# A change to a kernel

A Trainium2 kernel in Tile. Each change is traced through the code before it is run; then its result is given, and at the end why.

## The inputs

From the reference program:

~~~python
D_MODEL = 1024
BATCH = 1
SEQ = 256
DEPTH = 1
MIX_WIDTH = D_MODEL
ATT_HEADS = 8
ATT_HEAD_DIM = 64
ATT_W = ATT_HEADS * ATT_HEAD_DIM
ROPE_DIM = ATT_HEAD_DIM // 4
ROPE_THETA = 500000.0
MOBA_BLOCK = 256
MOBA_TOPK = 3
Q_BLOCK = 64
MLSTM_HEADS = 4
MLSTM_QK_DIM = 64
MLSTM_V_DIM = 128
ML_QK_W = MLSTM_HEADS * MLSTM_QK_DIM
ML_V_W = MLSTM_HEADS * MLSTM_V_DIM
MLSTM_CHUNK = 64
D_FF = 4 * D_MODEL
EPS = 1e-6
IN_SPLITS = (ATT_W, ATT_W, ATT_W, ML_QK_W, ML_QK_W, ML_V_W, ML_V_W, MLSTM_HEADS, MLSTM_HEADS)
IN_WIDTH = 3 * ATT_W + 2 * ML_QK_W + 2 * ML_V_W + 2 * MLSTM_HEADS
DEPTH_2 = 2
ATTN_HEADS = 4
HEAD_DIM = 64
ATTN_W = ATTN_HEADS * 2 * HEAD_DIM
ROT_DIM = HEAD_DIM // 4
Q_BLOCK_2 = 128
CONV_W = 512
CONV_K = 31
D_FF_2 = ((int(math.ceil(8 * D_MODEL / 3)) + 255) // 256) * 256
N_BRANCH = 2
Q_OFF = 0
K_OFF = Q_OFF + ATTN_W
V_OFF = K_OFF + ATTN_W
C_OFF = V_OFF + ATTN_W
G_OFF = C_OFF + 2 * CONV_W
N_IN = G_OFF + N_BRANCH * D_MODEL
N_MOD = 6
def setup_inputs(seed=0):
    out = dict(first_inputs(seed))
    for name, value in second_inputs(seed + 1).items():
        if name != "x":
            out[name + "_2"] = value
    return out
def setup_inputs(seed=0):
    import zlib
    import numpy as np
    out = dict(_drawn_inputs(seed))
    spreads = {}
    factors = {'b_igate': 28.357,
     'g_mlstm_out': 3.505,
     'g_mix_post': 3.405,
     'g_mlp_pre': 4.018,
     'g_mlp_post': 4.231,
     'ada_b_2': 3.423,
     'norm1_g_2': 8.0,
     'lambda_q1_2': 6.925,
     'lambda_k1_2': 5.012,
     'subln_g_2': 38.71,
     'dw_conv_b_2': 25.402,
     'conv_ln_g_2': 45.947,
     'conv_ln_b_2': 43.769,
     'norm2_g_2': 8.0,
     'final_g_2': 32.152,
     'lambda_q2_2': 2.698}
    for name, (base, spread) in spreads.items():
        noise = np.random.default_rng([zlib.crc32(name.encode()), seed]).standard_normal(out[name].shape)
        drawn = base * np.exp(spread * noise) if base else spread * noise
        out[name] = __import__('jax').numpy.asarray(drawn.astype(out[name].dtype))
    for name, factor in factors.items():
        out[name] = (out[name] * factor).astype(out[name].dtype)
    return out
~~~

## The kernel

This version passes the check below. Parts that the changes do not touch are left out, as marked.

~~~python
import math
from collections import deque
from contextlib import ExitStack
import numpy as np
import concourse.bass as bass
import concourse.tile as tile
from concourse import mybir
from concourse._compat import with_exitstack
FT = mybir.dt.float32
FR = mybir.dt.float32r
I32 = mybir.dt.int32
AF = mybir.ActivationFunctionType
OP = mybir.AluOpType
PSUM = bass.MemoryType.PSUM
D = 1024
S = 256
KC = D // 128
NL = 2
FF1 = 4096
FF2 = 2816
THETA = 500000.0
NEG = -1e30
HB, RB, XB = 9, 8, 4
SLACK = 2
HOLD0, HOLDZ, HOLDF = 8, 8, 7
CAP = 6
POOL = 0.75
QKV_TAPS, QKV_POOL = 6, 1.0
GATE_TAPS, GATE_POOL = 4, 1.0
LN_POOL = 0.75
ADA = ((6, 10, 2), (22, 43, 19), (64, 69, 1), (80, 104, 22), (138, 151, 4))
LAG = 3
PRE1, PRE2 = 3, 2
UPC, GAC = (3, 1), (3, 2)
TAIL = 5
ST = (1, 1, 4, 1)
EARLY, CHAIN, TWO = 1, 3, 0
GATES = 3
LN = (1, 2, 2)
SIG = (1, 2)
FDEL, ZDEL = 2, 3
RED, ROWD = 5, 8
ATT = (0, 1, 2, 4, 5, 6, 7)
COLS1 = dict(aq=(0, 512), ak=(512, 512), av=(1024, 512), mq=(1536, 256), mk=(1792, 256), mv=(2048, 512),
             mo=(2560, 512))
ORDER1 = ("av", "mq", "mk", "mv", "mo")
LAM0 = [0.8 - 0.6 * math.exp(-0.3 * l) for l in range(NL)]
@with_exitstack
def tile_hybrid_then_diff(ctx: ExitStack, tc: tile.TileContext, I, out: bass.AP):
    nc = tc.nc
    V, A, G, T = nc.vector, nc.scalar, nc.gpsimd, nc.tensor
    cst = ctx.enter_context(tc.tile_pool(name="cst", bufs=1))
    wp = ctx.enter_context(tc.tile_pool(name="wp", bufs=1))
    sb = ctx.enter_context(tc.tile_pool(name="sb", bufs=1))
    pp = ctx.enter_context(tc.tile_pool(name="pp", bufs=1, space=PSUM))
    ctx.enter_context(tc.manual_schedule())
    def acc_tile():
        return pp.tile([128, 512], FT, name="bank", bufs=8)
    ps_tile = acc_tile
    def sc_tile():
        return sb.tile([128, 512], FT, name="sc", bufs=3)
    def st_tile():
        return sb.tile([128, 8], FT, name="st", bufs=12)
    def xn_tile(shape=(128, 1024)):
        return sb.tile(list(shape), FT, name="xn", bufs=2)
    def row_tile(src, off=0, n=1024, name="row"):
        t = sb.tile([128, 1024], FT, name=name)
        nc.sync.dma_start(t[:, :n], bass.AP(tensor=src.tensor, offset=src.offset + off, ap=[[0, 128], [1, n]]))
        return t
    plan = []
    def w_rows(w, r0, tag):
        plan.append((tag, w[r0:r0 + 256, :].rearrange("(k p) n -> p k n", p=128), "r"))
    def w_cols(w, c0, n, tag, part=None, kind="k"):
        v = w[:, c0:c0 + n].rearrange("(k p) n -> p k n", p=128)
        plan.append((tag, v if part is None else v[:, 4 * part:4 * part + 4, :], kind))
    def w_block(w, c0, tag):
        for u in range(2):
            w_cols(w, c0, 512, tag, u)
    def w_pair(*specs):
        for u in range(2):
            for w, c0, tag in specs:
                w_cols(w, c0, 512, tag, u)
    def ada_units(layer):
        aw = I["ada_w_2"][layer]
        for vec in range(6):
            for n in range(2):
                for u in range(2):
                    c0 = vec * 1024 + n * 512
                    v = aw[u * 512:(u + 1) * 512, c0:c0 + 512]
                    yield (("ada", layer, vec, n, u), v.rearrange("(k p) n -> p k n", p=128), "a")
    def plan_ffn(ng, pre, ups, down):
        def up(g):
            for w, c0, tag in ups:
                w_cols(w, c0 + g * 256, 256, tag, kind="c" if g < UPC[0] or g >= ng - UPC[1] else "k")
        for g in range(pre, LAG):
            up(g)
        for g in range(LAG, ng):
            up(g)
            w_rows(down[0], (g - LAG) * 256, down[1])
        for g in range(ng - LAG, ng):
            w_rows(down[0], g * 256, down[1])
    w1 = I["w_in"][0]
    def plan_block1():
        w_pair((w1, 0, "aq"), (w1, 512, "ak"))
        for tag in ORDER1:
            c0, n = COLS1[tag]
            if n == 512:
                w_block(w1, c0, tag)
            else:
                w_cols(w1, c0, n, tag, kind="c")
        for r in range(4):
            w_rows(I["w_out"][0], r * 256, "out1")
        up = I["w_up"][0]
        w_cols(up, 0, 512, "up", 0)
        w_cols(up, 512, 256, "up")
        w_cols(up, 0, 512, "up", 1)
        plan_ffn(FF1 // 256, PRE1, ((up, 0, "up"),), (I["w_down"][0], "down"))
    def plan_layer(l):
        w = I["w_in_2"][l]
# ... lines 120 to 122 left out
        for j in range(8):
            w_cols(w, 2560 + j * 256, 256, "gate", kind="c" if j < GAC[0] or j >= 8 - GAC[1] else "k")
        for j in range(2):
            w_cols(I["w_attn_o_2"][l], j * 512, 512, "ao", kind="c")
# ... lines 127 to 130 left out
        wf = I["w_ffn_in_2"][l]
        w_pair((wf, 0, "fg"), (wf, FF2, "fu"))
        plan_ffn(FF2 // 256, PRE2, ((wf, 0, "fg"), (wf, FF2, "fu")), (I["w_ffn_out_2"][l], "fo"))
    plan_block1()
    for l in range(NL):
        plan_layer(l)
    at = {}
    slots = [lo + j * (hi - lo) // n for lo, hi, n in ADA for j in range(n)]
    for u, i in zip((u for l in range(NL) for u in ada_units(l)), slots, strict=True):
        at.setdefault(i, []).append(u)
    main = list(plan)
    plan.clear()
    for i, u in enumerate(main):
        plan.append(u)
        plan.extend(at.get(i, ()))
    raws = {}
    halves = {}
    rot = dict(n=0.0, pool=POOL, cap=1 << 30, slack=SLACK, busy=False)
    state = dict(dma=0, step=0, made=0, taken=0, done=0)
    labels = []
    def issue_dma():
        if state["dma"] >= 2 * len(plan):
            return
        j, h = divmod(state["dma"], 2)
        tag, v, kind = plan[j]
        a, b = v.shape[1:]
        v = v[:, :, h * (b // 2):(h + 1) * (b // 2)] if kind == "c" else v[:, h * (a // 2):(h + 1) * (a // 2), :]
        r = wp.tile([128, 1024], FT, name="raw", bufs=RB)[:, 0:v.shape[1] * v.shape[2]]
        r = r.rearrange("p (a b) -> p a b", a=v.shape[1])
        nc.sync.dma_start(r, v)
        raws[j, h] = r
        state["dma"] += 1
    def split(r, shape):
        n = shape[0] * shape[1]
        hi = wp.tile([128, 1024], FR, name="whi", bufs=HB)
        lo = wp.tile([128, 1024], FR, name="wlo", bufs=HB)
        hi = hi[:, :n].rearrange("p (a b) -> p a b", a=shape[0])
        lo = lo[:, :n].rearrange("p (a b) -> p a b", a=shape[0])
        A.activation(hi, r, AF.Copy)
        rot["n"] += rot["pool"]
        if rot["n"] >= 1.0:
            rot["n"] -= 1.0
            G.tensor_sub(lo, r, hi.bitcast(FT))
        else:
            V.tensor_sub(lo, r, hi.bitcast(FT))
        return hi, lo
    def do_step():
        j, h = divmod(state["step"], 2)
        tag, v, kind = plan[j]
        r = raws.pop((j, h))
        if kind == "a":
            ada_step(tag, r, h)
        else:
            halves[state["made"]] = split(r, (r.shape[1], r.shape[2]))
            labels.append(tag)
            state["made"] += 1
        state["step"] += 1
        issue_dma()
    def pump(most=99):
        while state["step"] < 2 * len(plan) and most > 0:
            most -= 1
            if plan[state["step"] // 2][2] != "a" and (
                    state["made"] >= min(state["done"] + HB - rot["slack"], rot["cap"])):
                break
            do_step()
    def take(tag):
        i = state["taken"]
        assert i < state["made"] and labels[i] == tag, (i, state, tag, labels[i:i + 2])
        state["taken"] = i + 1
        return halves.pop(i)
    pend = deque()
    chain = deque()
    fills = deque()
    fills2 = deque()
    bg = deque()
    delayed = []
    rate = dict(bg=4)
    def later(n, fn):
        delayed.append([n, fn])
    def step_gen(q):
        while q:
            try:
                next(q[0])
                return
            except StopIteration:
                q.popleft()
    def done():
        state["done"] += 1
        tick()
    def tick():
        for d in list(delayed):
            d[0] -= 1
            if d[0] <= 0:
                delayed.remove(d)
                d[1]()
        step_gen(fills)
        step_gen(fills2)
        if not rot["busy"]:
            step_gen(folds)
        pump()
        for _ in range(rate["bg"]):
            step_gen(bg)
    def drain_q(q):
        while q:
            step_gen(q)
    def settle(t):
        if t == 1:
            drain_q(pend)
    def mm3(o, lh, ll, rh, rl, start, stop):
        T.matmul(o, lh, rh, start=start, stop=False)
        T.matmul(o, lh, rl, start=False, stop=False)
        T.matmul(o, ll, rh, start=False, stop=stop)
    def mm_tok(o, xT, k, t, w, kk, cs, start, stop):
        ts = slice(t * 128, t * 128 + 128)
        mm3(o, xT[:, 0, k, ts], xT[:, 1, k, ts], w[0][:, kk, cs], w[1][:, kk, cs], start, stop)
    def mm_col(o, xT, k, w, kk, cs, start, stop):
        h, lo = (xT[0], xT[1]) if isinstance(xT, list) else (xT[:, 0], xT[:, 1])
        mm3(o, w[0][:, kk, cs], w[1][:, kk, cs], h[:, k, :], lo[:, k, :], start, stop)
    def a_block(tag, xT):
        acc = [acc_tile(), acc_tile()]
        for i in range(4):
            w = take(tag)
            for kk in range(2):
                k = 2 * i + kk
                for t in range(2):
                    mm_tok(acc[t], xT, k, t, w, kk, slice(0, 512), k == 0, k == 7)
            if i == 3:
                yield acc
            done()
    def pair(*tags):
        return [(tag, b, 4 * u + 2 * i, 2) for u in range(2) for b, tag in enumerate(tags) for i in range(2)]
    def a2_block(seq, xT, before, evac, hold):
        rot["slack"] = 0
        rot["cap"] = state["taken"] + hold
        while state["made"] < state["taken"] + hold:
            pump(1)
        rot["slack"] = SLACK
        ws = [take(tag) for tag, _, _, _ in seq[:hold]]
        def half(out, t, b, k0, kn, w):
            for kk in range(kn):
                k = k0 + kk
                mm_tok(out[b][:, 0:1024 // kn], xT, k, t, w, kk, slice(0, 1024 // kn), k == 0, k == 7)
        before(0)
        outs = []
        for t in range(2):
            if t == 1:
                rot["cap"] = 1 << 30
                if hold == len(seq):
                    evac(0, outs[0])
            outs.append([acc_tile(), acc_tile()])
            for q in range(hold):
                half(outs[t], t, *seq[q][1:], ws[q])
                if t == 0 and q == hold - 1 - EARLY:
                    before(1)
                if t == 1:
                    if q == len(seq) - 1:
                        evac(1, outs[1])
                    done()
        for q in range(hold, len(seq)):
            w = take(seq[q][0])
            for t in range(2):
                half(outs[t], t, *seq[q][1:], w)
                if q == len(seq) - 1:
                    evac(t, outs[t])
            done()
        rot["busy"] = False
    def b_block(tag, xT, after):
        ps = ps_tile().rearrange("p (c t) -> p c t", c=2)
        w = take(tag)
        if w[0].shape[1] == 8:
            for c in range(2):
                if c == 1:
                    w = take(tag)
                for k in range(8):
                    mm_col(ps[:, c, :], xT, k, w, k, slice(0, 128), k == 0, k == 7)
                if c == 1:
                    after(ps)
                done()
            return
        w = w, take(tag)
        for c in range(2):
            for k in range(8):
                mm_col(ps[:, c, :], xT, k, w[k // 4], k % 4, slice(c * 128, c * 128 + 128), k == 0, k == 7)
                if (c, k) == (1, 3):
                    state["done"] += 1
            if c == 0:
                tick()
        after(ps)
        done()
    def b4_half(tag, xT, after):
        ps = ps_tile().rearrange("p (c t) -> p c t", c=2)
        w = take(tag)
        for c in range(2):
            for k in range(4):
                mm_col(ps[:, c, :], xT, k, w, k, slice(c * 128, c * 128 + 128), k == 0, k == 3)
        after(ps)
        done()
    def r_half(tag, xT, k, acc, start, stop):
        w = take(tag)
        for t in range(2):
            for n in range(2):
                mm_tok(acc[t][n], xT, k, t, w, 0, slice(n * 512, n * 512 + 512), start, stop)
        done()
    def r_tail(tag, srcs, acc, fin, cap, need=None, last=False):
        rot["slack"] = 0
        pump()
        ws = [take(tag) for _ in srcs]
        rot["cap"] = state["taken"] + cap
        def mm(t, n, i):
            mm_tok(acc[t][n], srcs[i][0], srcs[i][1], t, ws[i], 0, slice(n * 512, n * 512 + 512),
                   False, i == len(ws) - 1)
        g = fin(0)
        for n in range(2):
            for i in range(len(ws)):
                if need and n == 0:
                    step_gen(fills2)
                    need(srcs[i][1])
                mm(0, n, i)
            next(g, None)
        chain.append(g)
        rot["busy"] = True
        g = fin(1)
        ahead = range(len(ws) if last else TWO)
        for i in ahead:
            mm(1, 0, i)
        if last:
            next(g, None)
        for i in range(len(ws)):
            if i == CHAIN:
                drain_q(chain)
            for n in range(1 if i in ahead else 0, 2):
                mm(1, n, i)
            if i == len(ws) - 1:
                if not last:
                    next(g, None)
                next(g, None)
                pend.append(g)
            done()
    def small(dst, src):
        nc.sync.dma_start(dst, src)
    x = [sb.tile([128, D], FT, name=f"x{t}") for t in range(2)]
    su = sb.tile([128, 4096], FT, name="T16", bufs=2)
    rows = su[:, 0:128]
    rowa = su[:, 128:256]
    lamr = su[:, 256:768].rearrange("p (l i d) -> p l i d", l=2, i=4)
    wif = su[:, 768:1056].rearrange("p (k n) -> p k n", k=8)
    crow = su[:, 1056:2080].rearrange("p (l n) -> p l n", l=2)
    row0 = su[0:8, 2080:2208]
    small(x[0], I["x"][0, 0:128, :])
    small(row0, I["g_mix_pre"].rearrange("l (j p) -> (l j) p", p=128))
    for _ in range(XB):
        issue_dma()
    small(x[1], I["x"][0, 128:256, :])
    for _ in range(XB, RB):
        issue_dma()
    ident = cst.tile([128, 128], FT, name="ident")
    G.memset(ident, 0.0)
    G.affine_select(out=ident, in_=ident, compare_op=OP.not_equal, fill=1.0, base=0,
                    pattern=[[-1, 128]], channel_multiplier=1)
    nhalf = cst.tile([128, 8], FT, name="nhalf")
    G.memset(nhalf, -0.5)
    G.memset(su[:, 0:256], 0.0)
    G.memset(wif, 0.0)
    ones = cst.tile([128, 128], FT, name="ones")
    V.memset(ones, 1.0)
    def rstd(o, ss, inv_n, eps):
        n = ss.shape[-1]
        G.tensor_scalar(ss, ss, inv_n, eps, op0=OP.mult, op1=OP.add)
        G.tensor_tensor(o, ss, nhalf[:, :n], op=OP.pow)
    def rstd2(o, st, eps):
        G.tensor_scalar(st[:, 0:1], st[:, 0:1], st[:, 1:2], eps, op0=OP.add, op1=OP.add)
        G.tensor_tensor(o, st[:, 0:1], nhalf[:, 0:1], op=OP.pow)
    def halves_of(v):
        return [v[:, n * 512:(n + 1) * 512] for n in range(2)]
    def square(t, n, xn, st):
        A.activation(halves_of(xn)[n], halves_of(x[t])[n], AF.Square, scale=1.0 / 32, accum_out=st[:, n:n + 1])
    def scale_x(t, xn, st):
        rstd2(st[:, 2:3], st, 1e-6)
        v, o = halves_of(x[t]), halves_of(xn)
        V.tensor_scalar(o[0], v[0], st[:, 2:3], None, op0=OP.mult)
        A.activation(o[1], v[1], AF.Copy, scale=st[:, 2:3])
    def pre_scale(t, ahead=0):
        st = st_tile()
        xn = xn_tile()
        for n in range(2):
            square(t, n, xn, st)
        pump(ahead)
        scale_x(t, xn, st)
        return xn
    def pre_trans(t, xn, hT, gc, bc):
        ts = slice(t * 128, (t + 1) * 128)
        for r in range(2):
# ... lines 423 to 428 left out
            for q in qs:
                for j in range(2):
                    b = bc(2 * q + j) if bc else 0.0
                    v = ps[q][:, j, :]
                    if q % 2 == 0:
                        V.tensor_scalar(v, v, gc(2 * q + j), b, op0=OP.mult, op1=OP.add)
                    else:
                        A.activation(v, v, AF.Identity, scale=gc(2 * q + j), bias=b)
            for q in qs:
                split_T(hT[:, 0, 2 * q:2 * q + 2, ts], hT[:, 1, 2 * q:2 * q + 2, ts], ps[q][:, 0:2, :])
            yield
    def run(gen):
        for _ in gen:
            pass
    def post_norm(t, acc, grow, xn, sx):
        st = st_tile()
        tmp = [sc_tile(), sc_tile()]
# ... lines 446 to 452 left out
        for n in range(2):
            V.scalar_tensor_tensor(xs[n], tmp[n], st[:, 3:4], xs[n], op0=OP.mult, op1=OP.add)
            square(t, n, xn(), sx)
    def post_gate(t, acc, grow, xn, sx):
        xs, g = halves_of(x[t]), halves_of(grow)
        for n in range(2):
            V.tensor_mul(acc[n], acc[n], g[n])
            V.tensor_add(xs[n], xs[n], acc[n])
            square(t, n, xn(), sx)
            if n == 0:
                yield
    def fin(post, t, acc, grow, gc, bc):
        st = st_tile()
        made = []
        def xn_of():
            if not made:
                made.append(xn_tile())
            return made[0]
        yield from post(t, acc, grow, xn_of, st)
        scale_x(t, made[0], st)
        yield
        yield from pre_trans(t, made[0], hT, gc, bc)
    def new_T():
        return sb.tile([128, 2, 8, 256], FR, name="T16", bufs=2)
    def split_T(dst_hi, dst_lo, full):
        A.activation(dst_hi, full, AF.Copy)
        V.tensor_sub(dst_lo, full, dst_hi.bitcast(FT))
    def scaled_T(dst_hi, dst_lo, full, g):
        A.activation(dst_hi, full, AF.Copy, scale=g)
        V.scalar_tensor_tensor(dst_lo, full, g, dst_hi.bitcast(FT), op0=OP.mult, op1=OP.subtract)
    p = ps_tile()
    T.transpose(p[:, 0:8], row0, ident[0:8, 0:8])
    col0 = cst.tile([128, 8], FT, name="col0")
# ... lines 486 to 492 left out
    posi = cst.tile([128, 2, 2], I32, name="posi")
    small(posi[:, 0, :], I["positions"].rearrange("o (t p) -> p (o t)", p=128))
    small(posi[:, 1, :], I["positions_2"].rearrange("o (t p) -> p (o t)", p=128))
    ROW = {}
# ... lines 497 to 509 left out
    bif = cst.tile([4, 2], FT, name="bif")
# ... lines 511 to 516 left out
    rc = cst.tile([128, 2, 2, 16], FT, name="rc")
    rs = cst.tile([128, 2, 2, 16], FT, name="rs")
    def rotary():
# ... lines 520 to 522 left out
        tmp = sb.tile([128, 384], FT, name="P", bufs=5)
# ... lines 524 to 533 left out
        MAGIC = 12582912.0
# ... lines 535 to 550 left out
    col = cst.tile([128, 128], FT, name="col")
    cw = cst.tile([128, 8, 32], FT, name="cw")
    cact = cst.tile([128, 8], FT, name="cact")
    sgl = cst.tile([128, 2], FT, name="sgl")
    wifh, wifl = (sb.tile([128, 384], FR, name="E", bufs=3)[:, 0:288].rearrange("p (k n) -> p k n", k=8)
                  for _ in range(2))
    nlam = cst.tile([128, 2], FT, name="nlam")
    mask = cst.tile([128, 256], FT, name="mask")
    modc = cst.tile([128, NL, 6, 8], FT, name="modc")
    def gcol(nm, j):
        return col[:, ROW[nm] + j:ROW[nm] + j + 1]
    same = cst.tile([128, 128], FT, name="same")
    quad = cst.tile([128, 32], FT, name="quad")
# ... lines 564 to 607 left out
    adab = cst.tile([128, NL, 6, 8], FT, name="adab")
    scr = nc.dram_tensor("gate_rows", (NL * 2, 1024), FT, kind="Internal").ap()
    ada = {}
    folds = deque()
    made = set()
    written = set()
    def ada_step(tag, r, h):
        _, layer, vec, n, u = tag
# ... lines 616 to 626 left out
    def fold(layer, vec, n, a):
        yield
        if n == 0:
            ada["fold"] = sb.tile([128, 32], FT, name="fold", bufs=2)
        R = ada["fold"]
        aT = sc_tile()
        V.transpose(aT, a)
        V.tensor_reduce(R[:, n * 16:(n + 1) * 16], aT.rearrange("p (b j) -> p b j", j=32),
                        axis=mybir.AxisListType.X, op=OP.add)
        if n == 1:
            later(RED, lambda: ada_reduce(layer, vec, R))
# ... lines 638 to 652 left out
    def gate_row(layer, vec):
        if rot["busy"]:
            return later(1, lambda: gate_row(layer, vec))
        p = ps_tile()
        T.transpose(p[0:8, 0:128], modc[:, layer, vec, :], ident)
        g8 = sb.tile([128, 2, 128], FT, name="y", bufs=2)[0:8, 0, :]
        V.tensor_copy(g8, p[0:8, 0:128])
        i = layer * 2 + (vec == 5)
        written.add((layer, vec))
        G.dma_start(scr[i:i + 1, :].rearrange("o (j p) -> (o j) p", p=128), g8)
    def mod(l, vec, j):
        assert (l, vec) in made
        return modc[:, l, vec, j:j + 1]
    def gate_tile(layer, vec):
        assert (layer, vec) in written
        return row_tile(scr, (layer * 2 + (vec == 5)) * 1024)
    def ab_tile(shape, dt=FT):
        return sb.tile(list(shape), dt, name="AB", bufs=4)
    def rope(r, t, s):
        X = r[:, t].rearrange("p (h d) -> p h d", d=64)
        tmp = sb.tile([128, 384], FT, name="P", bufs=5)
        ta = tmp[:, 0:128].rearrange("p (h d) -> p h d", h=8)
        tb = tmp[:, 128:256].rearrange("p (h d) -> p h d", h=8)
        G.tensor_mul(ta, X[:, :, 0:16], rc[:, s, t, None, :].to_broadcast([128, 8, 16]))
        G.tensor_mul(tb[:, :, 0:8], X[:, :, 8:16], rs[:, s, t, None, 0:8].to_broadcast([128, 8, 8]))
        G.tensor_mul(tb[:, :, 8:16], X[:, :, 0:8], rs[:, s, t, None, 8:16].to_broadcast([128, 8, 8]))
        G.tensor_add(X[:, :, 0:16], ta, tb)
    def qk_trans(qk, qkT, t):
        for a in range(2):
            p = ps_tile().rearrange("p (j t) -> p j t", j=4)
            for j in range(4):
                T.transpose(p[:, j, :], qk[a][:, t, j * 128:(j + 1) * 128], ident)
            A.activation(qkT[a][:, :, t * 128:(t + 1) * 128], p, AF.Copy)
            yield
    def scores(qkT, blk):
        pair = [ps_tile(), ps_tile()]
        for qs, ks, o in ((0, 128, 0), (128, 256, 128)):
            for ps, po in zip(pair, (0, 64)):
                T.matmul(ps[:, o:o + ks], qkT[0][po:po + 64, blk, qs:qs + 128], qkT[1][po:po + 64, blk, 0:ks],
                         start=True, stop=True)
        return pair
    def soft_exp(ps, stay):
        P = ps if stay else sb.tile([128, 384], FT, name="P", bufs=5)
        st = st_tile()
        sums = ps[:, 384:386] if stay else st[:, 2:4]
        V.tensor_tensor_reduce(P[:, 0:128], ps[:, 0:128], mask[:, 128:256], op0=OP.add, op1=OP.min,
                               scale=-0.125, scalar=3e38, accum_out=st[:, 0:1])
        V.tensor_tensor_reduce(P[:, 128:384], ps[:, 128:384], mask, op0=OP.add, op1=OP.min,
                               scale=-0.125, scalar=3e38, accum_out=st[:, 1:2])
        A.activation(P[:, 0:128], P[:, 0:128], AF.Exp, bias=st[:, 0:1], scale=-1.0, accum_out=sums[:, 0:1])
        A.activation(P[:, 128:384], P[:, 128:384], AF.Exp, bias=st[:, 1:2], scale=-1.0,
                     accum_out=sums[:, 1:2])
        return P, st, sums
    def p_trans(P):
        ps = ps_tile()
        for j in range(3):
            T.transpose(ps[:, j * 128:(j + 1) * 128], P[:, j * 128:(j + 1) * 128], ident)
        PT = sb.tile([128, 384], FT, name="P", bufs=5)
        A.activation(PT, ps[:, 0:384], AF.Copy)
        return PT
    def hid_tile():
        return ab_tile((128, 2, 2, 256), FR)
    def ffn(ng, pre, prefix, up, down_tag, fin, mid=None, last=False):
        hid = {}
        prefix(hid)
        for g in range(pre, LAG):
            hid[g] = up(g)
        acc = [[acc_tile() for _ in range(2)] for _ in range(2)]
        for g in range(LAG, ng):
            if mid and g == ng - 3:
                mid()
            hid[g] = up(g)
            if g == LAG:
                assert FDEL < 3
                drain_q(fills)
            h = hid.pop(g - LAG)
            for kk in range(2):
                r_half(down_tag, h, kk, acc, g == LAG and kk == 0, False)
        srcs = [(hid[g], kk) for g in range(ng - LAG, ng) for kk in range(2)]
        r_tail(down_tag, srcs, acc, lambda t: fin(t, acc[t]), CAP, last=last)
    def hid_from_tok(h, full, t):
        ps = ps_tile().rearrange("p (c t) -> p c t", c=4)
        for c in range(2):
            T.transpose(ps[:, c, :], full[:, c * 128:(c + 1) * 128], ident)
        ts = slice(t * 128, t * 128 + 128)
        split_T(h[:, 0, :, ts], h[:, 1, :, ts], ps[:, 0:2, :])
    qk = [ab_tile((128, 2, 512)) for _ in range(2)]
    qkT = []
    vt = sb.tile([128, 2, 512], FT, name="vt")
    gm4 = cst.tile([4, 256], FT, name="gm4")
    uc = cst.tile([128, 2, 2, 4], FT, name="uc")
    live = {}
    def mlstm_gates():
        while not set_up:
            yield
        for _ in range(GATES):
# ... lines 749 to 760 left out
        A.activation(e, e, AF.Exp, scale=-1.0)
        V.tensor_scalar(zf, zf, 0.0, None, op0=OP.min)
        yield
        V.tensor_scalar(s, e, 2.0, None, op0=OP.add)
        V.reciprocal(s, s)
        V.tensor_mul(s, s, e)
        V.tensor_mul(s2, s, s)
        V.tensor_scalar(pl, s2, 1.0 / 17, None, op0=OP.mult)
        yield
        for n in (15, 13, 11, 9, 7, 5, 3):
            V.scalar_tensor_tensor(pl, pl, 1.0 / n, s2, op0=OP.add, op1=OP.mult)
        yield
        V.scalar_tensor_tensor(pl, pl, 1.0, s, op0=OP.add, op1=OP.mult)
        V.scalar_tensor_tensor(zf, pl, -2.0, zf, op0=OP.mult, op1=OP.add)
        V.tensor_tensor_scan(b, zf, zf, 0.0, op0=OP.add, op1=OP.bypass)
        V.tensor_sub(ig, ig, b)
        V.tensor_tensor_scan(m, ig, ig, 0.0, op0=OP.max, op1=OP.max)
# ... lines 778 to 782 left out
    def before(t):
        if t == 1:
            run(pre_trans(1, xn[1], hT, lambda j: col0[:, j:j + 1], None))
    def evac(t, acc):
        for a in range(2):
            A.activation(qk[a][:, t, :], acc[a], AF.Copy)
        def gen():
            for a in range(2):
                rope(qk[a], t, 0)
                yield
        fills.append(gen())
        if t == 0:
            fills.append(setup())
    a2_block(pair("aq", "ak"), hT, before, evac, HOLD0)
    mixT = new_T()
    mixed = set()
    def need(k):
        while k not in mixed:
            assert fills or fills2
            step_gen(fills)
            step_gen(fills2)
    def attention1():
        qkT.extend(ab_tile((128, 4, 256)) for _ in range(2))
        for t in range(2):
            yield from qk_trans(qk, qkT, t)
        for i in range(11):
            while i > 2 and "av" not in ready:
                yield
            if 0 <= i - 3 < 8:
                h = i - 3
                if h % 2 == 1:
                    ps = ps_tile()
                    PT = [live.pop((h - 1, "T")), live.pop((h, "T"))]
# ... lines 816 to 824 left out
            if i < 8:
# ... lines 826 to 829 left out
                P = sb.tile([128, 384], FT, name="P", bufs=5)
# ... lines 831 to 835 left out
    mqk = sb.tile([128, 2, 2, 256], FT, name="cu")
    vone = ones[:, 0:1]
    ready = set()
    def mlstm():
        ct = ab_tile((128, 1024))
        Y = ab_tile((128, 4, 2, 128))
# ... lines 842 to 856 left out
        def decay(h):
            pm = ps_tile()
            T.matmul(pm[:, 0:256], negh[:, h, :], m, start=True, stop=True)
            E = sb.tile([128, 384], FT, name="E", bufs=3)
            V.tensor_add(E[:, 0:256], pm[:, 0:256], maskT)
            V.tensor_add(E[:, 256:384], pm[:, 128:256], maskT[:, 0:128])
            A.activation(E[:, 0:256], E[:, 0:256], AF.Exp, bias=uc[:, 0, 0, h:h + 1])
            A.activation(E[:, 256:384], E[:, 256:384], AF.Exp, bias=uc[:, 0, 1, h:h + 1])
            live[h, "E"] = E
        def weigh(h):
            if h % 2 == 0:
                live["w"] = [ps_tile(), ps_tile()]
                for cs, qs, ks in ((slice(0, 256), slice(0, 256), slice(0, 128)),
                                   (slice(256, 384), slice(128, 256), slice(128, 256))):
                    for ps, po in zip(live["w"], (0, 64)):
                        T.matmul(ps[:, cs], mqk[po:po + 64, 1, h // 2, ks], mqk[po:po + 64, 0, h // 2, qs],
                                 start=True, stop=True)
            E = live[h, "E"]
            V.scalar_tensor_tensor(E, live["w"][h % 2][:, 0:384], 0.125, E, op0=OP.mult, op1=OP.mult)
        def read(h):
            E = live.pop((h, "E"))
# ... lines 878 to 896 left out
        def scale(h):
            po, st = live.pop((h, "y"))
            for t in range(2):
                A.activation(Y[:, h, t, :], po[:, t, 0:128], AF.Copy, scale=st[:, 6 + t:7 + t])
        def gate(h):
            V.tensor_mul(Y[:, h], Y[:, h], gm[:, :, h * 128:(h + 1) * 128])
        def put(h):
            ps = ps_tile()
            for t in range(2):
                T.transpose(ps[:, t * 128:(t + 1) * 128], Y[:, h, t, :], ident)
            scaled_T(mixT[:, 0, 4 + h, :], mixT[:, 1, 4 + h, :], ps[:, 0:256], gcol("go", h))
            mixed.add(4 + h)
        i = gated = placed = 0
        while placed < 4:
            if placed < gated:
                put(placed)
                placed += 1
            if gated < i - 3 and "mo" in ready:
                gate(gated)
                gated += 1
            if i < 7 and (i < 2 or "mv" in ready):
                for lag, fn in ((3, scale), (2, read), (1, weigh), (0, decay)):
                    if 0 <= i - lag < 4:
# ... lines 920 to 923 left out
    for tag in ORDER1:
        if tag in ("mq", "mk"):
            b_block(tag, hT, lambda ps, a=("mq", "mk").index(tag): A.activation(mqk[:, a], ps, AF.Copy))
            if tag == "mk":
                later(1, lambda: fills2.append(mlstm()))
            continue
        if tag == "mv":
# ... lines 931 to 933 left out
        for acc in a_block(tag, hT):
            for t in range(2):
                if tag == "av":
                    A.activation(vt[:, t, :], acc[t], AF.Copy)
                elif tag == "mv":
                    A.activation(v1[:, t], acc[t].rearrange("p (h d) -> p h d", h=4), AF.Copy)
                else:
                    A.activation(gm[:, t, :], acc[t], AF.Sigmoid)
            ready.add(tag)
    gmix = row_tile(I["g_mix_post"])
    acc = [[acc_tile() for _ in range(2)] for _ in range(2)]
    for k in range(8 - TAIL):
        need(k)
        r_half("out1", mixT, k, acc, k == 0, False)
    hT = new_T()
    mlp_c = (lambda j: gcol("g_mlp_pre", j), None)
    r_tail("out1", [(mixT, k) for k in range(8 - TAIL, 8)], acc,
           lambda t: fin(post_norm, t, acc[t], gmix, *mlp_c), CAP, need)
    gmlp = row_tile(I["g_mlp_post"])
    def prefix1(hid):
        for g in range(PRE1):
            hid[g] = hid_tile()
        def evac(t, outs):
            fl = []
            for o in (outs[0], outs[1][:, 0:256]):
                r = sc_tile()
                n = o.shape[1]
                A.activation(r[:, 0:n], o, AF.Relu)
                V.tensor_mul(r[:, 0:n], r[:, 0:n], o)
                fl.append(r)
            def gen():
                for g in range(PRE1):
                    hid_from_tok(hid[g], fl[g // 2][:, g % 2 * 256:], t)
                    yield
            later(FDEL, lambda: fills.append(gen()))
        a2_block([("up", 0, 0, 2), ("up", 0, 2, 2), ("up", 1, 0, 4), ("up", 1, 4, 4), ("up", 0, 4, 2), ("up", 0, 6, 2)],
                 hT, settle, evac, 6)
    def up1(g):
        h = hid_tile()
        def ev(ps):
            r = sc_tile().rearrange("p (c t) -> p c t", c=2)
            A.activation(r, ps, AF.Relu)
            V.tensor_mul(ps, r, ps)
            split_T(h[:, 0], h[:, 1], ps)
        b_block("up", hT, ev)
        return h
    def to_layer(l, fin):
        gc = lambda j: mod(l, 1, j)
        bc = lambda j: mod(l, 0, j)
        return lambda t, acc: fin(t, acc, gc, bc)
    def end_mlp(t, acc, gc, bc):
        nonlocal hT
        if t == 0:
            hT = new_T()
        yield from fin(post_norm, t, acc, gmlp, gc, bc)
    ffn(FF1 // 256, PRE1, prefix1, up1, "down", to_layer(0, end_mlp))
    for l in range(NL):
        cu = sb.tile([128, 4, 286], FT, name="cu")
        G.memset(cu[:, :, 0:30], 0.0)
        attended = []
        uT = []
        def evac(t, acc):
            sg = sc_tile()
            A.activation(sg, acc[1], AF.Sigmoid)
            V.tensor_mul(sg, acc[0], sg)
            def gen():
                p = ps_tile().rearrange("p (j t) -> p j t", j=4)
                for j in range(4):
                    T.transpose(p[:, j, :], sg[:, j * 128:(j + 1) * 128], ident)
                A.activation(cu[:, :, 30 + t * 128:158 + t * 128], p, AF.Copy)
                if t == 1:
                    bg.append(conv())
                yield
            later(ZDEL, lambda: fills.append(gen()))
        def conv():
            sums = [v.rearrange("p (j t) -> p j t", j=2)[:, j, :] for v in (acc_tile(), acc_tile()) for j in range(2)]
            for j in range(4):
                V.tensor_scalar(sums[j], cu[:, j, 0:256], cw[:, l * 4 + j, 0:1], gcol("cb", l * 4 + j),
                                op0=OP.mult, op1=OP.add)
                yield
            ca = xn_tile((128, 4, 256))
            for k in range(1, 31):
                for j in range(4):
                    V.scalar_tensor_tensor(ca[:, j, :] if k == 30 else sums[j], cu[:, j, k:k + 256],
                                           cw[:, l * 4 + j, k:k + 1], sums[j], op0=OP.mult, op1=OP.add)
                    yield
            rate["bg"] = 1
            rot["pool"] = LN_POOL
            s3 = xn_tile((128, 4, 256))
            for _ in range(LN[0]):
                yield
            p = ps_tile()
            for j in range(4):
                T.matmul(p[:, 0:256], ones, ca[:, j, :], start=(j == 0), stop=(j == 3))
            V.scalar_tensor_tensor(ca, p[:, None, 0:256].to_broadcast([128, 4, 256]), -1.0 / 512, ca,
                                   op0=OP.mult, op1=OP.add)
            sq = cu[:, :, 0:256]
            for j in range(2):
# ... lines 1032 to 1039 left out
            st = st_tile()
            V.tensor_scalar(st[:, 0:2], p[:, 0:2], 1e-5, None, op0=OP.add)
            G.tensor_tensor(st[:, 2:4], st[:, 0:2], nhalf[:, 0:2], op=OP.pow)
            dg = s3[:, 3, :]
            for t in range(2):
                A.activation(dg[:, t * 128:(t + 1) * 128], ident, AF.Copy, scale=st[:, 2 + t:3 + t])
            for _ in range(LN[2]):
                yield
            while not attended:
                yield
            p = ps_tile()
# ... lines 1051 to 1068 left out
        vt = sb.tile([128, 2, 512], FT, name="vt")
# ... lines 1070 to 1076 left out
        def attention2():
# ... lines 1078 to 1081 left out
            def score(h, c):
                if c == 1:
                    live["s"] = scores(qkT, h)
                live[h, c] = soft_exp(live["s"][c], c == 0)
                if c == 1:
                    _, st, sums = live[h, c]
                    V.reciprocal(st[:, 4:6], sums)
            def combine(h):
                E0, s0, sums = live.pop((h, 0))
                P1, s1, _ = live.pop((h, 1))
                V.scalar_tensor_tensor(s1[:, 6:8], s1[:, 4:6], nlam[:, l:l + 1], sums, op0=OP.mult, op1=OP.mult)
                A.activation(s0[:, 4:6], sums, AF.Square, scale=1e-5 ** 0.5)
                for q, cs in ((0, slice(0, 128)), (1, slice(128, 384))):
                    V.scalar_tensor_tensor(P1[:, cs], P1[:, cs], s1[:, 6 + q:7 + q], E0[:, cs],
                                           op0=OP.mult, op1=OP.add)
                live[h, "P"] = P1, s0
            def turn(h):
                P, st = live.pop((h, "P"))
                live[h, "T"] = p_trans(P), st
            def read(h):
# ... lines 1102 to 1108 left out
                y = sb.tile([128, 2, 128], FT, name="y", bufs=2)
# ... lines 1110 to 1115 left out
            def scale(h):
                y, ps, st = live[h, "y"]
                for t in range(2):
                    A.activation(y[:, t, :], ps[:, t * 128:(t + 1) * 128], AF.Copy, scale=st[:, 2 + t:3 + t])
            def put(h):
                y = live.pop((h, "y"))[0]
                ps = ps_tile()
                for t in range(2):
                    T.transpose(ps[:, t * 128:(t + 1) * 128], y[:, t, :], ident)
                scaled_T(oT[0][:, h, :], oT[1][:, h, :], ps[:, 0:256], sgl[:, l:l + 1])
            steps = (lambda h: score(h, 1), lambda h: score(h, 0), combine, turn, read, scale, put)
            for i in range(ATT[-1] + 7):
                for e, fn in sorted(zip(ATT, steps), key=lambda s: -s[0]):
                    h, odd = divmod(i - e, 2)
                    if not odd and 0 <= h < 4:
                        fn(h)
                yield
            attended.append(1)
        fills.append(attention2())
        for acc in a_block("v", hT):
# ... lines 1136 to 1138 left out
        gt = sb.tile([128, 16, 256], FT, name="T16", bufs=2)
        rate["bg"] = min(rate["bg"], GATE_TAPS)
        rot["pool"] = GATE_POOL
        for j in range(8):
            b_block("gate", hT, lambda ps, j=j: A.activation(gt[:, 2 * j:2 * j + 2, :], ps, AF.Copy))
        drain_q(fills)
        def sig(j):
            A.activation(gt[:, 4 * j:4 * j + 4, :], gt[:, 4 * j:4 * j + 4, :], AF.Sigmoid)
        sig(0)
        sig(1)
        for j in range(4):
            if j in SIG:
                sig(2 + SIG.index(j))
            b4_half("ao", oT, lambda ps, j=j: V.tensor_mul(gt[:, 2 * j:2 * j + 2, :], gt[:, 2 * j:2 * j + 2, :], ps))
        drain_q(bg)
        rot["pool"] = POOL
        mixT = new_T()
        g1 = gate_tile(l, 2)
        def co(ps, j):
            V.tensor_mul(ps, gt[:, 8 + 2 * j:10 + 2 * j, :], ps)
            V.tensor_add(ps, gt[:, 2 * j:2 * j + 2, :], ps)
            split_T(mixT[:, 0, 2 * j:2 * j + 2, :], mixT[:, 1, 2 * j:2 * j + 2, :], ps)
        for j in range(4):
            b4_half("co", uT, lambda ps, j=j: co(ps, j))
        acc = [[acc_tile() for _ in range(2)] for _ in range(2)]
        for k in range(8 - TAIL):
            r_half("out2", mixT, k, acc, k == 0, False)
        hT = new_T()
        r_tail("out2", [(mixT, k) for k in range(8 - TAIL, 8)], acc,
               lambda t: fin(post_gate, t, acc[t], g1, lambda j: mod(l, 4, j), lambda j: mod(l, 3, j)), CAP)
        gfin = row_tile(I["final_g_2"], name="vt") if l == NL - 1 else None
        g2 = []
        def prefix2(hid):
            for g in range(PRE2):
                hid[g] = hid_tile()
            def evac(t, outs):
                r = sc_tile()
                A.activation(r, outs[0], AF.Silu)
                V.tensor_mul(r, r, outs[1])
                def gen():
                    for g in range(PRE2):
                        hid_from_tok(hid[g], r[:, g * 256:], t)
                        yield
                later(FDEL, lambda: fills.append(gen()))
            a2_block(pair("fg", "fu"), hT, settle, evac, HOLDF)
        def up2(g):
            h = hid_tile()
            sg = []
            def ev_g(ps):
                s = sc_tile().rearrange("p (c t) -> p c t", c=2)
                A.activation(s, ps, AF.Silu)
                sg.append(s)
            def ev_u(ps):
                V.tensor_mul(ps, sg[0], ps)
                split_T(h[:, 0], h[:, 1], ps)
            b_block("fg", hT, ev_g)
            b_block("fu", hT, ev_u)
            return h
        def end_layer(t, acc, gc, bc):
            nonlocal hT
            if t == 0:
                hT = new_T()
            yield from fin(post_gate, t, acc, g2[0], gc, bc)
        def end_all(t, acc):
            st = st_tile()
            o = xn_tile()
            yield from post_gate(t, acc, g2[0], lambda: o, st)
            rstd2(st[:, 2:3], st, 1e-6)
            for n, (v, u, g) in enumerate(zip(halves_of(x[t]), halves_of(o), halves_of(gfin))):
                V.scalar_tensor_tensor(u, v, st[:, 2:3], g, op0=OP.mult, op1=OP.mult)
                nc.sync.dma_start(out[0, t * 128:(t + 1) * 128, n * 512:(n + 1) * 512], u)
            yield
        ffn(FF2 // 256, PRE2, prefix2, up2, "fo", end_all if l == NL - 1 else to_layer(l + 1, end_layer),
            lambda: g2.append(gate_tile(l, 5)), l == NL - 1)
_INS = ["x", "positions", "g_mix_pre", "w_in", "b_igate", "b_fgate", "g_mlstm_out", "w_out", "g_mix_post",
        "g_mlp_pre", "w_up", "w_down", "g_mlp_post", "c_2", "positions_2", "ada_w_2", "ada_b_2", "norm1_g_2",
        "w_in_2", "lambda_q1_2", "lambda_k1_2", "lambda_q2_2", "lambda_k2_2", "subln_g_2", "w_attn_o_2",
        "dw_conv_w_2", "dw_conv_b_2", "conv_ln_g_2", "conv_ln_b_2", "w_conv_o_2", "w_out_2", "norm2_g_2",
        "w_ffn_in_2", "w_ffn_out_2", "final_g_2"]
def kernel(**inputs):
    import concourse.bacc as _bacc
    import concourse.tile as _tile
    from concourse.bass_utils import run_bass_kernel_spmd as _run
    nc = _bacc.Bacc("TRN2", target_bir_lowering=False, num_devices=1)
    arrays, aps = {}, {}
    for name in _INS:
        a = np.ascontiguousarray(inputs[name])
        arrays[f"in_{name}_dram"] = a
        aps[name] = nc.dram_tensor(f"in_{name}_dram", a.shape, mybir.dt.from_np(a.dtype),
                                   kind="ExternalInput").ap()
    o = nc.dram_tensor("out_0_dram", (1, S, D), FT, kind="ExternalOutput").ap()
# ... lines 1230 to 1234 left out
~~~

## The check

Each version is built for the chip and then run in the instruction-level simulator with its race detector on. The run must end, and the outputs must be finite and agree with the reference within bounds. A version can fail by a data race, a semaphore race, a deadlock, NaN or inf, wrong values, a read of memory that it has not written, or a refusal by the build. The simulator fills memory that was never written with NaN and refuses most reads of bytes that still belong to an earlier tile. Tile gives a tile its slot at its first write; tiles of one tag take their slots in the order in which the code first writes them, while other ready work may be reordered; a deadlock over slots is found when the kernel is built. The race detector takes semaphore waits and drains, with what follows from them, as order. Queue order serves between TensorE's matmuls and transposes, except in the row-tile case below; on another engine it does not order a compute instruction's write after an earlier compute instruction's read, whatever the distance. It also counts as data races, when nothing orders them, two engines on one PSUM bank and 32-partition quadrant, reads included; two matmuls from different row tiles of one tiling mode into one bank and quadrant; and two Pool instructions in which different Q7 cores both read or both write the same 16 partitions, the cores being counted from each operand's start partition. A wait on an engine's compute instruction covers its earlier compute instructions. Most reads of SBUF or PSUM bytes last written under another tensor's name are refused, padding included.

## Change 1, to the kernel above

~~~diff
--- before.py
+++ after.py
@@ -34,7 +34,8 @@
 UPC, GAC = (3, 1), (3, 2)
 TAIL = 5
 ST = (1, 1, 4, 1)
-EARLY, CHAIN, TWO = 1, 3, 0
+EARLY = 1
+NORM_AT, GATE_AT = 4, 3
 GATES = 3
 LN = (1, 2, 2)
 SIG = (1, 2)
@@ -145,8 +146,10 @@
         plan.extend(at.get(i, ()))
     raws = {}
     halves = {}
-    rot = dict(n=0.0, pool=POOL, cap=1 << 30, slack=SLACK, busy=False)
-    state = dict(dma=0, step=0, made=0, taken=0, done=0)
+    rot = dict(n=0.0, pool=POOL, cap=1 << 30, slack=SLACK, busy=False, share=POOL)
+    state = dict(dma=0, step=0, made=0, taken=0, done=0, extra=0)
+    spare = deque()
+    extra = set()
     labels = []
     def issue_dma():
         if state["dma"] >= 2 * len(plan):
@@ -162,8 +165,13 @@
         state["dma"] += 1
     def split(r, shape):
         n = shape[0] * shape[1]
-        hi = wp.tile([128, 1024], FR, name="whi", bufs=HB)
-        lo = wp.tile([128, 1024], FR, name="wlo", bufs=HB)
+        if spare:
+            hi, lo = spare.popleft()
+            state["extra"] += 1
+            extra.add(state["made"])
+        else:
+            hi = wp.tile([128, 1024], FR, name="whi", bufs=HB)
+            lo = wp.tile([128, 1024], FR, name="wlo", bufs=HB)
         hi = hi[:, :n].rearrange("p (a b) -> p a b", a=shape[0])
         lo = lo[:, :n].rearrange("p (a b) -> p a b", a=shape[0])
         A.activation(hi, r, AF.Copy)
@@ -190,7 +198,7 @@
         while state["step"] < 2 * len(plan) and most > 0:
             most -= 1
             if plan[state["step"] // 2][2] != "a" and (
-                    state["made"] >= min(state["done"] + HB - rot["slack"], rot["cap"])):
+                    state["made"] >= min(state["done"] + HB + state["extra"] + len(spare) - rot["slack"], rot["cap"])):
                 break
             do_step()
     def take(tag):
@@ -214,8 +222,12 @@
                 return
             except StopIteration:
                 q.popleft()
+    def passed():
+        if state["done"] in extra:
+            state["extra"] -= 1
+        state["done"] += 1
     def done():
-        state["done"] += 1
+        passed()
         tick()
     def tick():
         for d in list(delayed):
@@ -265,6 +277,7 @@
         while state["made"] < state["taken"] + hold:
             pump(1)
         rot["slack"] = SLACK
+        rot["pool"] = rot["share"]
         ws = [take(tag) for tag, _, _, _ in seq[:hold]]
         def half(out, t, b, k0, kn, w):
             for kk in range(kn):
@@ -312,7 +325,7 @@
             for k in range(8):
                 mm_col(ps[:, c, :], xT, k, w[k // 4], k % 4, slice(c * 128, c * 128 + 128), k == 0, k == 7)
                 if (c, k) == (1, 3):
-                    state["done"] += 1
+                    passed()
             if c == 0:
                 tick()
         after(ps)
@@ -331,11 +344,11 @@
             for n in range(2):
                 mm_tok(acc[t][n], xT, k, t, w, 0, slice(n * 512, n * 512 + 512), start, stop)
         done()
-    def r_tail(tag, srcs, acc, fin, cap, need=None, last=False):
+    def r_tail(tag, srcs, acc, fin, at, need=None, last=False):
         rot["slack"] = 0
         pump()
         ws = [take(tag) for _ in srcs]
-        rot["cap"] = state["taken"] + cap
+        rot["cap"] = state["made"]
         def mm(t, n, i):
             mm_tok(acc[t][n], srcs[i][0], srcs[i][1], t, ws[i], 0, slice(n * 512, n * 512 + 512),
                    False, i == len(ws) - 1)
@@ -350,14 +363,17 @@
         chain.append(g)
         rot["busy"] = True
         g = fin(1)
-        ahead = range(len(ws) if last else TWO)
+        ahead = range(len(ws) if last else 0)
         for i in ahead:
             mm(1, 0, i)
         if last:
             next(g, None)
         for i in range(len(ws)):
-            if i == CHAIN:
+            if i == at:
                 drain_q(chain)
+                rot["cap"] = state["taken"] + CAP
+                rot["share"], rot["pool"] = rot["pool"], 0.0
+                pump()
             for n in range(1 if i in ahead else 0, 2):
                 mm(1, n, i)
             if i == len(ws) - 1:
@@ -712,7 +728,7 @@
         return PT
     def hid_tile():
         return ab_tile((128, 2, 2, 256), FR)
-    def ffn(ng, pre, prefix, up, down_tag, fin, mid=None, last=False):
+    def ffn(ng, pre, prefix, up, down_tag, fin, at, mid=None, last=False):
         hid = {}
         prefix(hid)
         for g in range(pre, LAG):
@@ -729,7 +745,10 @@
             for kk in range(2):
                 r_half(down_tag, h, kk, acc, g == LAG and kk == 0, False)
         srcs = [(hid[g], kk) for g in range(ng - LAG, ng) for kk in range(2)]
-        r_tail(down_tag, srcs, acc, lambda t: fin(t, acc[t]), CAP, last=last)
+        if not last:
+            more = new_T().rearrange("p a k t -> p (a k t)")
+            spare.extend((more[:, i:i + 1024], more[:, i + 1024:i + 2048]) for i in (0, 2048))
+        r_tail(down_tag, srcs, acc, lambda t: fin(t, acc[t]), at, last=last)
     def hid_from_tok(h, full, t):
         ps = ps_tile().rearrange("p (c t) -> p c t", c=4)
         for c in range(2):
@@ -948,7 +967,7 @@
     hT = new_T()
     mlp_c = (lambda j: gcol("g_mlp_pre", j), None)
     r_tail("out1", [(mixT, k) for k in range(8 - TAIL, 8)], acc,
-           lambda t: fin(post_norm, t, acc[t], gmix, *mlp_c), CAP, need)
+           lambda t: fin(post_norm, t, acc[t], gmix, *mlp_c), NORM_AT, need)
     gmlp = row_tile(I["g_mlp_post"])
     def prefix1(hid):
         for g in range(PRE1):
@@ -986,7 +1005,7 @@
         if t == 0:
             hT = new_T()
         yield from fin(post_norm, t, acc, gmlp, gc, bc)
-    ffn(FF1 // 256, PRE1, prefix1, up1, "down", to_layer(0, end_mlp))
+    ffn(FF1 // 256, PRE1, prefix1, up1, "down", to_layer(0, end_mlp), NORM_AT)
     for l in range(NL):
         cu = sb.tile([128, 4, 286], FT, name="cu")
         G.memset(cu[:, :, 0:30], 0.0)
@@ -1165,7 +1184,7 @@
             r_half("out2", mixT, k, acc, k == 0, False)
         hT = new_T()
         r_tail("out2", [(mixT, k) for k in range(8 - TAIL, 8)], acc,
-               lambda t: fin(post_gate, t, acc[t], g1, lambda j: mod(l, 4, j), lambda j: mod(l, 3, j)), CAP)
+               lambda t: fin(post_gate, t, acc[t], g1, lambda j: mod(l, 4, j), lambda j: mod(l, 3, j)), GATE_AT)
         gfin = row_tile(I["final_g_2"], name="vt") if l == NL - 1 else None
         g2 = []
         def prefix2(hid):
@@ -1208,7 +1227,7 @@
                 V.scalar_tensor_tensor(u, v, st[:, 2:3], g, op0=OP.mult, op1=OP.mult)
                 nc.sync.dma_start(out[0, t * 128:(t + 1) * 128, n * 512:(n + 1) * 512], u)
             yield
-        ffn(FF2 // 256, PRE2, prefix2, up2, "fo", end_all if l == NL - 1 else to_layer(l + 1, end_layer),
+        ffn(FF2 // 256, PRE2, prefix2, up2, "fo", end_all if l == NL - 1 else to_layer(l + 1, end_layer), GATE_AT,
             lambda: g2.append(gate_tile(l, 5)), l == NL - 1)
 _INS = ["x", "positions", "g_mix_pre", "w_in", "b_igate", "b_fgate", "g_mlstm_out", "w_out", "g_mix_post",
         "g_mlp_pre", "w_up", "w_down", "g_mlp_post", "c_2", "positions_2", "ada_w_2", "ada_b_2", "norm1_g_2",
~~~

### Trace

1. The hunks in order.
- Constants: `CHAIN` and `TWO` go, `NORM_AT=4` and `GATE_AT=3` come; `HB=9` and `CAP=6` stay.
- `rot` gains `share`, `state` gains `extra`, and a deque `spare` and a set `extra` are new.
- `split` may take `hi, lo` from `spare` instead of the tags `whi` and `wlo`.
- `pump` raises its limit by `state["extra"] + len(spare)`.
- `passed()` replaces the bare increment of `done`, in `done()` and in `b_block`.
- `a2_block` restores `rot["pool"]` from `rot["share"]`.
- `r_tail` takes `at`, sets `cap` to `made` at first, then at `i == at` drains `chain`, sets the cap to `taken + CAP`, sets `pool` to 0.0 and pumps.
- `ffn` allocates one more `T16` tile when not last and makes two hi/lo pairs of it.
- The call sites pass `NORM_AT` or `GATE_AT`.

2. Names and arguments. Do all calls fit? `ffn(..., fin, at, mid=None, last=False)` receives `to_layer(0, end_mlp), NORM_AT` once, and `..., GATE_AT, lambda, l == NL - 1` per layer. Both `r_tail` calls outside `ffn` replace `CAP` in place. The parameter `at` shadows the planning dict only inside those functions, and the dict is used before them. `len(ws)` is 6 in `ffn` and 5 for `TAIL`, so indices 3 and 4 are always reached and `chain` is always drained. The printed lines use `CHAIN` and `TWO` nowhere else.

3. Shapes of the spares. `new_T()` is `[128, 2, 8, 256]` in FR, 4096 elements a partition, contiguous. The pairs are 0:1024 with 1024:2048, and 2048:3072 with 3072:4096, so they are disjoint and end at the last element. `split` slices `[:, :n]` with n at most 1024. The dtype equals that of `whi`, so `A.activation`, the subtract on `hi.bitcast(FT)` and the matmul operands stay legal. Each matmul reads only the slice that `split` wrote under the same tile, so no unwritten byte is read.

4. Slots of `T16`, two buffers. Block 1: `su` and the first `hT`, then `mixT` in su's slot, the MLP `hT` in the other, `more` in mixT's slot, layer 0's `hT` in the MLP hT's slot. Can the first write of `more` wait for something later? mixT's printed readers are the `out1` matmuls, emitted long before. Can the new `hT` be stuck? It needs the MLP `hT` released, whose readers are the `up` matmuls, all emitted before `r_tail`. Could `hT` be written before `more`, swapping slots? `r_tail` pumps before it creates `fin(0)`, so `more` is written first if that pump has room, which step 5 counts.

5. Counts at the end of an `ffn`. Let `done` be d. The ticks run with slack 2, so made is d+7 once they are full. `r_tail` sets slack 0, and with two spares the limit is d+9+0+2 = d+11. Splits d+7 and d+8 take the spares: `extra` becomes 2 and `len(spare)` 0, the sum unchanged. Splits d+9 and d+10 take `whi`. The ordinary halves outstanding are 11-2 = 9, exactly `HB`. The cap was put back to `1 << 30` inside `a2_block` at t=1, so it does not block this pump. `ws` covers d to d+5, so the spares hold the second and third halves of the next block.

6. Does `passed()` credit the right half? `extra` stores `state["made"]` at the split, which is the half's index. `done` rises in take order: in `a2_block` by q, in `b_block` first at `(1, 3)`, once the last read of `w[0]` has been emitted, then at the end, and in `r_tail` by i. When `done` is d+7, `extra` falls by 1 as `done` rises by 1, so the limit stays put: a spare's release frees no `whi` slot. Ordinary halves therefore never exceed 9 emitted and unread. A new `whi` waits only for matmuls already emitted, which closes the slot deadlock.

7. `more` until `gt`. Layer 0's `gt` takes its slot at its first write, in the first `gate` block. The readers of `more` are the matmuls of the layer's first `a2_block`, for d+7 and d+8. That block comes before the gates. Is its call printed? It lies in lines left out, but the plan puts those weights ahead of `gate`, and `take` asserts the label order, so the readers precede `gt`. Layer 0's end repeats this: `mixT` in the layer hT's slot, the ffn `hT` in gt's slot, `more` in mixT's, the next `hT` in the ffn hT's, and layer 1's `gt` waits for `more`. The last `ffn` allocates none.

8. The caps. After `ws`, taken is d+6 and made d+11, so cap d+11 stops ordinary splits while i is below `at`. At `i == 4`, cap is d+12 and `done` d+4; the limit d+4+9+2 exceeds 12, so one half is split. It is normal half number 10, and the first four have been read by emitted matmuls. For `out2` without spares: made d+9, taken d+5, cap d+11 at i=3, limit d+12; two splits, with three halves already read.

9. Can `a2_block` loop for ever in `while state["made"] < state["taken"] + hold: pump(1)`? There `done == taken`; the limit is at least taken+9 while hold is at most 8, and `cap` is taken+hold. After an `r_tail` made enters at taken+6 at most, so it never exceeds the six-half hold of `prefix1`. Raw halves come from `issue_dma` in plan order after each step, eight ahead as earlier.

10. `pool` set to 0.0. Every lo subtract in that stretch goes to VectorE with two SBUF inputs starting at partition 0, so the quadrants match. `share` holds the old value, and `a2_block` restores it after the prefill. The first `a2_block` reads the initial `share=POOL`. `rot["n"]` merely stops advancing.

11. Ada timing. Frozen caps do not stop units of kind "a" in `pump`. Can an assert in `mod` or `gate_tile` fail now? By the plan, layer 0 starts at main index 48, and its vectors 0 to 4 are planned by index 42; layer 1 starts near 107, its first 20 units end near 103, and units 104 to 137 bring none. The two additional halves therefore reach no new ada unit at either `ffn` tail. `folds` wait on `busy` as in the printed code; `ada_step` is partly left out.

12. PSUM. `drain_q(chain)` comes one trip later for the norm tails. The banks of t=0 are read in `post`, already stepped after each n; the generator only moves later between matmuls. No bank is newly shared.

13. Weighing. No certain failure was found. The riskiest new access is the write into `more` in a reused `T16` slot with readers in the next layer; it is closed by the emitted `out` matmuls before it and by the order of the first `a2_block` ahead of `gt`. The remaining doubt is in lines left out that might use `T16` or the removed names. The forecast is a pass.

Verdict before the run: it passes the check (chance of passing: 87 in 100).

### Result

The version passed the check. It also gave the right result on a Trainium2 chip.

## Why change 1 passed

A near version deadlocked:

~~~text
DeadlockException: Deadlock detected!
Tile w_182 (needed by I-184, InstTensorTensor from kernel.py::172) is waiting for a slot of tag 'w' (without tag= or offset=, a tile's tag is its name) of pool 'wp' (bufs=26); all of that tag's slots are held by w_111, w_112, w_115, w_117, w_119, w_121, w_123, w_125, w_127, w_129, w_131, w_133, w_135, w_137, w_139, w_141, w_143, w_149, w_150, w_181, w_78, w_80, w_83, w_85, w_87, w_89.
If the tiles on a line above must be live at the same time, raise bufs= for their tag or give some of them another tag.
  line 1238, in kernel: with _tile.TileContext(nc) as tc:
~~~

From that version to this one (the hunks that bear on the fault; 5 others are left out):

~~~diff
--- before.py
+++ after.py
@@ -21,5 +21,5 @@
 THETA = 500000.0
 NEG = -1e30
-HB, RB, FB, XB = 11, 26, 8, 4
+HB, RB, XB = 9, 8, 4
 SLACK = 2
 HOLD0, HOLDZ, HOLDF = 8, 8, 7
@@ -157,5 +159,5 @@
         a, b = v.shape[1:]
         v = v[:, :, h * (b // 2):(h + 1) * (b // 2)] if kind == "c" else v[:, h * (a // 2):(h + 1) * (a // 2), :]
-        r = wp.tile([128, 1024], FT, name="w", bufs=RB)[:, 0:v.shape[1] * v.shape[2]]
+        r = wp.tile([128, 1024], FT, name="raw", bufs=RB)[:, 0:v.shape[1] * v.shape[2]]
         r = r.rearrange("p (a b) -> p a b", a=v.shape[1])
         nc.sync.dma_start(r, v)
@@ -164,6 +166,13 @@
     def split(r, shape):
         n = shape[0] * shape[1]
-        hi, lo = (wp.tile([128, 1024], FR, name="w", bufs=RB)[:, :n].rearrange("p (a b) -> p a b", a=shape[0])
-                  for _ in range(2))
+        if spare:
+            hi, lo = spare.popleft()
+            state["extra"] += 1
+            extra.add(state["made"])
+        else:
+            hi = wp.tile([128, 1024], FR, name="whi", bufs=HB)
+            lo = wp.tile([128, 1024], FR, name="wlo", bufs=HB)
+        hi = hi[:, :n].rearrange("p (a b) -> p a b", a=shape[0])
+        lo = lo[:, :n].rearrange("p (a b) -> p a b", a=shape[0])
         A.activation(hi, r, AF.Copy)
         rot["n"] += rot["pool"]
@@ -185,14 +194,10 @@
             state["made"] += 1
         state["step"] += 1
-        refill()
-    def refill():
-        while (state["dma"] < 2 * len(plan)
-               and state["dma"] - state["step"] + 2 * (state["made"] - state["done"]) + 2 < RB):
-            issue_dma()
+        issue_dma()
     def pump(most=99):
         while state["step"] < 2 * len(plan) and most > 0:
             most -= 1
             if plan[state["step"] // 2][2] != "a" and (
-                    state["made"] >= min(state["done"] + HB - rot["slack"], rot["cap"])):
+                    state["made"] >= min(state["done"] + HB + state["extra"] + len(spare) - rot["slack"], rot["cap"])):
                 break
             do_step()
~~~

The place most easily broken is slot supply during the splits that run ahead of any matmul. Here raw halves have their own tag, `name="raw"` with `RB=8`, and each step issues at most one more. `whi` and `wlo` are bounded by `state["done"] + HB + state["extra"] + len(spare) - rot["slack"]`. Ordinary halves emitted but unread therefore never exceed 9, and spares are counted apart.

The near version puts raw, hi and lo under one tag, `bufs=26`. `refill` tests the total only when issuing a DMA, while `pump` tests only halves. A split consumes one raw and adds two tiles, and that raw stays live until lo is written.

The splits made before the first `a2_block`'s matmuls fit the message exactly. After split one, `refill` fills to 22 raws plus 2 tiles, 24. After split two there are 21 raws plus w_111, w_112, w_149, w_150: 25. The third split's hi, w_181, makes 26, and its lo, w_182, needs a 27th slot. The held list has 21 other names: w_78 to w_89 (six) and w_115 to w_143 (fifteen). The last readers of the finished halves are the matmuls of t=1, which stand on TensorE behind the t=0 matmuls that need the stuck lo, so nothing frees a slot. The rule comes from the code and the message: the tiles of one tag that must be live at the same time must not exceed its `bufs`.

The trace in hindsight. The forecast was right. Steps 5, 6 and 8 decided it. Recounted: made d+7 rises to d+11, with two spares and 9 ordinary halves; at `i == 4` the cap d+12 allows one split after four reads; for `out2` the cap d+11 allows two splits after three. No step's conclusion is false here, but step 11's opening sentence is too wide: it holds only for an ada unit that is next in the plan, since `pump` breaks at a stopped half and the units behind it wait; by that step's own count none stood there. Step 7 leaned on left-out lines for the layer's first `a2_block`, and step 11 on the left-out part of `plan_layer` for index 107. The pass settles both doubts for the build, and the chip run gave the right result.

To carry over. When tiles of several roles share one tag, or a prefetch limit is raised, count every live tile of that tag at the middle of each split, source included, each up to its last reader. A test made only where one role is issued does not bound the others.
